# A change to a kernel

A Trainium2 kernel in raw Bass. Each change is traced through the code before it is run; then its result is given, and at the end why.

## The inputs

From the reference program:

~~~python
D_MODEL = 1024
BATCH = 1
SEQ = 256
DEPTH = 1
HEAD_DIM = 64
QBLOCK = 128
EPS = 1e-5
SWA_HEADS = 8
SWA_KV_HEADS = 2
SWA_WINDOW = 128
DIFF_HEADS = 4
NSA_HEADS = 8
NSA_KV_HEADS = 2
CMP_BLOCK = 32
CMP_STRIDE = 16
CMP_HIDDEN = 256
SEL_BLOCK = 64
SEL_TOPN = 16
SEL_QCHUNK = 32
NSA_WINDOW = 512
BRANCH_WIDTH = 512
N_BRANCHES = 3
N_EXPERTS = 32
TOP_K = 4
D_EXPERT = D_MODEL
SWIGLU_LIMIT = 7.0
SWIGLU_ALPHA = 1.702
MOE_BLOCK = 128
A_Q = SWA_HEADS * HEAD_DIM
A_KV = SWA_KV_HEADS * HEAD_DIM
B_QK = DIFF_HEADS * 2 * HEAD_DIM
B_V = DIFF_HEADS * 2 * HEAD_DIM
C_Q = NSA_HEADS * HEAD_DIM
C_KV = NSA_KV_HEADS * HEAD_DIM
NSA_GATES = NSA_HEADS * 3
MERGE_GATES = N_BRANCHES * D_MODEL
IN_SPLITS = (A_Q, A_KV, A_KV, B_QK, B_QK, B_V, C_Q, C_KV, C_KV, C_KV, C_KV, C_KV, C_KV, NSA_GATES, MERGE_GATES)
IN_WIDTH = sum(IN_SPLITS)
DEPTH_2 = 2
GRID_W = 64
CTX_LEN = 256
N_MOD = 9
D_FF = 2816
NA_HEADS = 8
NA_HEAD_DIM = 64
NA_WIDTH = NA_HEADS * NA_HEAD_DIM
NA_KH = 8
NA_KW = 16
def setup_inputs(seed=0):
    out = dict(first_inputs(seed))
    for name, value in second_inputs(seed + 1).items():
        if name != "x":
            out[name + "_2"] = value
    return out
def setup_inputs(seed=0):
    import zlib
    import numpy as np
    out = dict(_drawn_inputs(seed))
    spreads = {}
    factors = {'b_in': 3.574,
     'sinks': 7.095,
     'diff_lambda': 5.343,
     'cmp_pos': 5.94,
     'cmp_b1': 8.0,
     'cmp_b2': 8.0,
     'router_b': 3.652,
     'exp_b1': 8.0,
     'exp_b2': 8.0,
     'mod_b_2': 3.183,
     'norm_g_2': 3.962,
     'na_rpb_2': 8.0,
     'final_g_2': 2.865}
    for name, (base, spread) in spreads.items():
        noise = np.random.default_rng([zlib.crc32(name.encode()), seed]).standard_normal(out[name].shape)
        drawn = base * np.exp(spread * noise) if base else spread * noise
        out[name] = jnp.asarray(drawn.astype(out[name].dtype))
    for name, factor in factors.items():
        out[name] = (out[name] * factor).astype(out[name].dtype)
    return out
~~~

## The kernel

This version passes the check below. Parts that the changes do not touch are left out, as marked.

~~~python
from contextlib import ExitStack
import numpy as np
import concourse.bass as bass
from concourse import mybir
# ... lines 5 to 10 stand in the diff
P = 128
D = 1024
T = 256
DC = D // P
TB = T // P
EPS1, EPS2 = 1e-5, 1e-6
HD = 64
N_EXPERTS, TOP_K = 32, 4
LIMIT, ALPHA = 7.0, 1.702
NCMP = (T - 32) // 16 + 1
LAM_INIT = 0.8 - 0.6 * 1.0
NEG = -1e30
FF = 2816
FC = FF // P
N_MOD = 9
GRID_W, ROWS = 64, T // 64
# ... lines 27 to 30 left out
Z_V = [Z_VA, Z_VB, Z_VB + 1, Z_VB + 2, Z_VB + 3, Z_VSL, Z_VWN]
# ... lines 32 to 37 stand in the diff
VECS = [
    ("c", DC), ("mod_b", 6 * DC), ("norm1", DC), ("norm2", DC), ("b_in", Z_ALL), ("final1", DC),
# ... lines 40 to 44 left out
VEC_AT = {}
# ... lines 46 to 52 left out
CONST_AT = {}
# ... lines 54 to 58 left out
ATT = [(kind, blk, g) for kind in ("swa", "slc", "win", "diff") for blk in range(TB) for g in range(2)]
NA_STEPS = [(blk, pair) for blk in range(TB) for pair in range(4)]
MODS = [(1, 0, g, 1) for g in range(6)] + [(2, layer, g, 2 if (layer, g) < (0, 5) else 1)
# ... lines 62 to 67 stand in the diff
    return [6 + s // 4 for s in range(lo, hi) if s % 4 == 3]
class Plan:
    def __init__(self):
        self.units, self.n_units = {}, 0
        self.slots, self.stream = {}, []
# ... lines 73 to 85 stand in the diff
            self.slots[name].append(len(self.stream))
            if k + 2 < k_chunks:
                self.n_slot_signals += 1
# ... lines 89 to 96 stand in the diff
            self.mod_at.append(len(self.stream))
            self.n_mod_slots += 1
            self.released[len(self.stream)] = ("mods", self.n_mod_slots)
            k = 2 * ((self.n_mod_slots - 1) % 4)
            self.stream.append(("mod_w" if block_ == 1 else "mod_w_2", layer, k, 2, g * D, D))
def make_plan():
# ... lines 103 to 107 left out
    for n, (c0, nc_) in enumerate(Z_PASSES):
# ... lines 109 to 137 left out
    while p.n_units % 4:
        p.unit("pad")
        p.n_pad = p.n_units
    p.moe_unit, p.moe_slot, p.moe_signals = p.n_units, len(p.stream), p.n_slot_signals
# ... lines 142 to 171 stand in the diff
            p.unit("na_scores0")
            for s in range(len(NA_STEPS)):
                if s + 1 < len(NA_STEPS):
                    p.unit(f"na_scores{s + 1}")
                p.unit(f"na_turn{s}")
# ... lines 177 to 188 stand in the diff
    for n, (_, _, _, conds) in enumerate(MODS):
        mine = [(at + c) % MOD_SUMS for c in range(conds)]
        buffers.append(mine)
        earlier.append([holder[b] for b in mine])
# ... lines 193 to 197 left out
PLAN = make_plan()
U = PLAN.units
# ... lines 200 to 202 left out
        self.eng, self.sem, self.n, self.per_turn, self.turn, self.first = eng, sem, 0, 0, None, 0
# ... lines 204 to 212 left out
        self.turn, self.per_turn, self.first = turn, per_turn, self.n
# ... lines 214 to 216 left out
def build(nc, ins, out):
    with ExitStack() as ctx:
        def sb(name, shape, dt=F32):
            return ctx.enter_context(nc.sbuf_tensor(name, shape, dt))
        sems = {}
        def sem(name):
# ... lines 223 to 232 stand in the diff
        cs2 = sb("cs2", [P, DC, 2])
        mod1 = sb("mod1", [P, 6, DC])
        mod2 = sb("mod2", [P, 2, N_MOD, DC, 2])
        mod_sums = sb("mod_sums", [P, MOD_SUMS, D])
        stats = sb("stats", [P, 4, len(ATT), 4])
# ... lines 238 to 243 stand in the diff
            at, width = VEC_AT[name]
            v = vecs[:, at:at + width]
            return v
        def const(name):
            at, width = CONST_AT[name]
            return consts[:, at:at + width]
        ident, ones, before = const("ident"), const("ones"), const("before")
        def area(at, *dims):
            n = int(np.prod(dims))
            assert at + n <= ARENA, (at, n)
            v = arena[:, at:at + n]
            if len(dims) == 2:
                v = v.rearrange("p (a b) -> p a b", a=dims[0])
            if len(dims) == 3:
                v = v.rearrange("p (a b c) -> p a b c", a=dims[0], b=dims[1])
            return v
# ... lines 260 to 273 left out
        cT = area(0, DC, T)
# ... lines 275 to 277 left out
        at = 6144
# ... lines 279 to 283 left out
        for name in ("g", "u", "sig"):
            moe[name] = (at, DC * CAP)
            at += DC * CAP
        assert at <= ARENA
# ... lines 288 to 295 stand in the diff
        pool_band = area(12288, TB, 4, T)
# ... lines 297 to 299 left out
        pool_mapped = area(2048, TB, 512)
# ... lines 301 to 306 stand in the diff
        psum_free = [sem(f"psum_free{i}") for i in range(4)]
        dve_steps = sem("dve_steps")
        def unit(u):
            return psum[:, u % 4, :]
        def open_unit(pe, u, turn=None, per_turn=0, free=None):
            n = u // 4
            if turn is not None:
                pe.wait_ge((free or psum_free)[u % 4], turn * (per_turn // 4) + n)
            elif n:
                pe.wait_ge((free or psum_free)[u % 4], n)
        def await_unit(eng, u, turn=None, per_turn=0, full=None):
            eng.wait_ge(full or psum_full, u + 1 if turn is None else turn * per_turn + (u + 1))
        def await_freed(eng, u, turn=None, per_turn=0, free=None):
# ... lines 320 to 341 stand in the diff
                    kind, n = MOE_RELEASE[j - RING]
                    if kind == "units":
                        sp.wait_ge(full, turn * 16 + (units + n))
                    else:
                        sp.wait_ge(used, turn * 18 + (signals + n))
# ... lines 347 to 357 left out
        landed_x = [sem(f"slot_landed_x{i}") for i in range(RING)]
        def many(eng):
            eng.wait_ge(sem("count_ready"), 1)
            return eng.value_load(count_max[0:1, 0:1], min_val=0, max_val=T)
        @block.sync
# ... lines 363 to 383 stand in the diff
                    kind, n = MOE_RELEASE[j + RING]
                    if kind == "units":
                        sp.wait_ge(psum_full, i * 16 + (PLAN.moe_unit + n - 16))
                    else:
                        sp.wait_ge(slots_used, i * 18 + (PLAN.moe_signals + n - 18))
                load_pairs(sp, i, PLAN.moe_slot, PLAN.moe_signals, PLAN.moe_unit, psum_full, slots_used, landed, 0,
                           before_turn)
            with sp.If(many(sp) > CAP):
                sp.wait_ge(psum_full, PLAN.moe_unit + 16 * PAIRS)
                def pair(sp, i, turn):
# ... lines 394 to 399 left out
                    for j, (name, e, k, half) in enumerate(MOE_SLOTS):
                        if j >= RING:
# ... lines 402 to 404 left out
                            else:
                                sp.wait_ge(used_x, turn * 18 + (18 + n))
                        else:
                            before_turn(j)
                        src = ins[name][i * 2 + e].rearrange("(k p) n -> p k n", p=P)[:, k:k + 2, half * D:(half + 1) * D]
                        sp.dma_start(slot_ap(PLAN.moe_slot + j), src).then_inc(
# ... lines 411 to 425 stand in the diff
        @block.gpsimd
        def _(pool):
            pool.wait_ge(sem("rpb_landed"), 16 * ROWS)
# ... lines 429 to 435 stand in the diff
        def _(act):
            act.dma_start(vecs[:, :], ins["vecs"]).then_inc(sem("vecs_landed"), 16)
            act.dma_start(consts[:, :], ins["consts"]).then_inc(sem("consts_landed"), 16)
            act.dma_start(xT[:, :, :], ins["xT"].rearrange("(k p) t -> p k t", p=P)).then_inc(sem("x_landed"), 16)
# ... lines 440 to 447 left out
            def norm(n, src, squares):
                act.activation(squares, src, ACT.Square).then_inc(sem("squares_ready"), 1)
                await_freed(act, U[f"norm{n}"])
                act.activation(rstd[:, 1, :], rstd[:, 0, :], ACT.Sqrt).then_inc(sem("root_ready"), 1)
# ... lines 452 to 515 left out
            act.wait_ge(sem("x_ready"), 1)
# ... lines 517 to 532 left out
            def experts(turn, u0, full, free, x):
# ... lines 534 to 549 left out
                for e in range(2):
                    ready(10 + e)
                    act.activation(moe_buf(("yN", e))[0:CAP, :], un(10 + e)[0:CAP, :], ACT.Copy).then_inc(
# ... lines 553 to 555 left out
            with act.If(many(act) > CAP):
# ... lines 557 to 587 stand in the diff
                act.activation(vnat2[:, 2 * n:2 * n + 2, :], unit(u).rearrange("p (b c) -> p b c", b=2),
                               ACT.Copy).then_inc(psum_free[u % 4], 1)
            u = U["pool_map"]
            await_unit(act, u)
            act.activation(pool_mapped, unit(u).rearrange("p (b c) -> p b c", b=2), ACT.Copy).then_inc(
# ... lines 593 to 611 left out
            u = U["na_oturn"]
# ... lines 613 to 636 stand in the diff
            def gemm(name, k_chunks, n_chunks, operands):
                slots, u0 = PLAN.slots[name], U[name]
                n_units = sum(-(-n // 4) for _, _, n in operands)
                for u in range(n_units):
                    open_unit(pe, u0 + u)
                for k in range(k_chunks):
# ... lines 643 to 647 left out
                    for rhs, c0, n in operands:
                        for j in range(n):
                            mm = pe.matmul(unit(u + j // 4)[:, (j % 4) * T:(j % 4 + 1) * T],
                                           w[:, k % 2, (c0 + j) * P:(c0 + j + 1) * P], rhs(k),
                                           start=(k == 0 and j % 2 == 0), stop=(k == k_chunks - 1),
                                           skip_group_check=True)
                            if k == k_chunks - 1 and (j % 4 == 3 or j == n - 1):
                                mm.then_inc(psum_full, 1)
# ... lines 656 to 661 stand in the diff
                pe.wait_ge(sem("mod_partials"), n + 1)
                open_unit(pe, u)
                for c in range(conds):
                    for j in range(DC):
                        at = j * conds + c
                        mm = pe.matmul(unit(u)[:, at:at + 1], mod_sums[:, MOD_BUFFERS[n][c], j * P:(j + 1) * P],
                                       ones[:, 0:1], start=True, stop=True)
                mm.then_inc(psum_full, 1)
            def norm(n, squares):
                pe.wait_ge(sem("squares_ready"), n + 1)
                u = U[f"norm{n}"]
                open_unit(pe, u)
                for k in range(DC):
                    mm = pe.matmul(unit(u)[:, 0:T], ones, squares[:, k, :], start=(k == 0), stop=(k == DC - 1))
# ... lines 676 to 683 stand in the diff
            norm(0, hT)
            pe.wait_ge(sem("h_ready"), 1)
# ... lines 686 to 806 left out
            pe.wait_ge(sem("h_ready"), 2)
# ... lines 808 to 835 left out
            def experts(turn, u0, s_base, signals, full, free, used, land, x):
                def opened(k):
                    open_unit(pe, u0 + k, turn, 16, free)
                def freed(k):
                    await_freed(pe, u0 + k, turn, 16, free)
                def expert_gemm(j0, k_unit, rhs):
                    opened(k_unit)
# ... lines 843 to 849 stand in the diff
                        for n in range(DC):
                            mm = pe.matmul(u[:, n * P:n * P + CAP], w[:, k % 2, n * P:(n + 1) * P], rhs[:, k, :],
                                           start=(k == 0 and n % 4 == 0), stop=(k == DC - 1),
                                           skip_group_check=True)
# ... lines 854 to 898 left out
            with pe.If(many(pe) > CAP):
                for q in range(4):
                    pe.wait_ge(psum_free[q], (PLAN.moe_unit + 16 * PAIRS) // 4)
                pe.sem_inc(full_x, 16)
                pe.sem_inc(used_x, 18)
                rounds_loop(pe, lambda eng, i, turn: experts(turn, 16, 0, 18, full_x, free_x, used_x, landed_x, "_x"))
# ... lines 905 to 931 stand in the diff
                for b in range(2):
                    for c in range(4):
                        at = (2 * n + b) * P
# ... lines 935 to 955 left out
            def na_scores(s):
# ... lines 957 to 959 left out
                for j in range(2):
                    rows = slice(64 * j, 64 * j + 64)
                    mm = pe.matmul(unit(u)[:, 512 * j:512 * j + 512], z2q[rows, pair, blk * P:(blk + 1) * P],
                                   z2k[rows, pair, :], start=True, stop=True)
# ... lines 964 to 970 stand in the diff
                    na_scores(s + 1)
# ... lines 972 to 996 left out
            mm.then_inc(psum_full, 1)
# ... lines 998 to 1016 stand in the diff
# ... lines 1017 to 1020 left out
            def chunks(u, n=4, width=T):
                return unit(u)[:, 0:n * width].rearrange("p (c t) -> p c t", c=n)
            def free(ins_, u):
                ins_.then_inc(psum_free[u % 4], 1)
            def finish(ins_, u, done):
                free(ins_, u)
                await_freed(dve, u)
                dve.sem_inc(sem(done), 1)
# ... lines 1029 to 1060 left out
                last.then_inc(sem("mod_slots_used"), 1)
                dve.wait_ge(sem("mod_slots_used"), i + 1)
# ... lines 1063 to 1092 left out
            def norm(n, src, dst, scale, shift, eps):
                u = U[f"norm{n}"]
                await_unit(dve, u)
                free(dve.tensor_scalar(rstd[:, 0, :], unit(u)[:, 0:T], 1.0 / D, eps, ALU.mult, ALU.add), u)
                dve.wait_ge(sem("root_ready"), n + 1)
                link(dve.reciprocal(rstd[:, 0, :], rstd[:, 1, :]))
                link(dve.tensor_tensor(dst, src, rstd[:, 0:1, :].broadcast_to([P, DC, T]), ALU.mult))
                for k in range(DC):
                    if shift is None:
                        last = dve.tensor_scalar(dst[:, k, :], dst[:, k, :], scale[:, k:k + 1], None, ALU.mult)
# ... lines 1103 to 1108 stand in the diff
                for i in range(8 + 4 * n, 12 + 4 * n):
# ... lines 1110 to 1260 left out
            def add_to(dst, u0, gate):
                for k in range(DC):
                    u = u0 + k // 4
                    if k % 4 == 0:
                        await_unit(dve, u)
                    last = dve.scalar_tensor_tensor(dst[:, k, :], unit(u)[:, (k % 4) * T:(k % 4 + 1) * T],
                                                    gate[:, k:k + 1], dst[:, k, :], ALU.mult, ALU.add)
                    if k == 3:
                        free(last, u)
                return last, u
# ... lines 1271 to 1388 left out
            last.then_inc(sem("x_ready"), 1)
# ... lines 1390 to 1428 stand in the diff
                last = dve.tensor_scalar(cat[:, 4 + g, :], unit(u)[:, g * T:(g + 1) * T],
# ... lines 1430 to 1443 left out
            for s in range(len(NA_STEPS)):
# ... lines 1445 to 1450 left out
                await_unit(dve, u)
                free(dve.tensor_tensor(na_o[:, blk, P * pair:P * pair + P].rearrange("p (h d) -> p h d", h=2),
# ... lines 1453 to 1462 stand in the diff
                await_freed(dve, U["conv1"] + half)
                await_unit(dve, u)
# ... lines 1465 to 1477 left out
            await_freed(dve, U["conv0"])
            await_freed(dve, U["conv0"] + 1)
# ... lines 1480 to 1486 stand in the diff
    c = {}
# ... lines 1488 to 1514 left out
def kernel(**inputs):
# ... lines 1516 to 1528 left out
        at = np.cumsum([512, 128, 128, 512, 512, 512, 512, 128, 128, 128, 128, 128, 128, 24])
# ... lines 1530 to 1552 left out
    first = GRID_W - 1 - np.arange(GRID_W)
# ... lines 1554 to 1567 left out
    for name, v in arrays.items():
        arrays[name] = v = np.ascontiguousarray(v)
        ins[name] = nc.dram_tensor(f"in_{name}", v.shape, mybir.dt.from_np(v.dtype), kind="ExternalInput").ap()
# ... lines 1571 to 1574 left out
~~~

## The check

Each version is built for the chip and then run in the instruction-level simulator with its race detector on. The run must end, and the outputs must be finite and agree with the reference within bounds. A version can fail by a data race, a semaphore race, a deadlock, NaN or inf, wrong values, a read of memory that it has not written, or a refusal by the build. The simulator fills memory that was never written with NaN and refuses most reads of bytes that still belong to an earlier tile.

## Change 1, to the kernel above

~~~diff
--- before.py
+++ after.py
@@ -5,6 +5,7 @@
 ALU = mybir.AluOpType
 ACT = mybir.ActivationFunctionType
 F32 = mybir.dt.float32
+F32R = mybir.dt.float32r
 BF16 = mybir.dt.bfloat16
 I32 = mybir.dt.int32
 AX_X = mybir.AxisListType.X
@@ -32,6 +33,9 @@
 Z_PASSES = [(0, 8), (8, 8), (16, 8), (24, 5)]
 RING = 12
 SLOT = 2 * D
+RING2, HIGHS = 8, 4
+FFN_PASSES = ((0, 8), (8, 8), (16, 6))
+FFNS = [(0, 0), (0, 1), (1, 0), (2, 0), (3, 0)]
 CAP = 96
 ROUNDS = -(-T // CAP)
 PAIRS = N_EXPERTS // 2
@@ -62,6 +66,10 @@
                                            for layer in range(2) for g in range(N_MOD)]
 MOD_SUMS = 3
 ATT_MOD_SLOTS = [4 * N_MOD * s // len(ATT) for s in range(len(ATT) + 1)]
+L1_MODS = 6 + N_MOD
+MOE_SLOTS = [("exp_w1", e, k, half) for e in range(2) for half in range(2) for k in range(0, DC, 2)] + \
+            [("exp_w2", e, k, 0) for e in range(2) for k in range(0, DC, 2)]
+MOE_RELEASE = [("units", 4 + j // 4 + 1) if j % 4 == 3 else ("slots", j // 4 * 3 + j % 4 + 1) for j in range(24)]
 def mod_unit(n):
     return f"mod{n}"
 def mods_ending(lo, hi):
@@ -73,13 +81,25 @@
         self.released = {}
         self.n_slot_signals = 0
         self.mod_at, self.n_mod_slots = [], 0
+        self.place, self.landing, self.before = [], [], []
+        self.holder, self.times, self.places = {}, {}, RING
+        self.split_at, self.split_no = [], {}
+    def placed(self):
+        while len(self.place) < len(self.stream):
+            s = len(self.place)
+            self.next = (self.next + 1) % self.places if s else 0
+            self.place.append(self.next)
+            self.before.append(self.holder.get(self.next))
+            self.times[self.next] = self.times.get(self.next, 0) + 1
+            self.landing.append(self.times[self.next])
+            self.holder[self.next] = s
     def unit(self, name, n=1):
         self.units[name] = self.n_units
         self.n_units += n
     def load(self, name, sources):
         self.slots[name] = len(self.stream)
         self.stream += sources
-    def gemm(self, name, tensor, index, k_chunks, col0, cols, n_units, mods_between=0):
+    def gemm(self, name, tensor, index, k_chunks, col0, cols, n_units, mods_between=0, split=False):
         self.unit(name, n_units)
         self.slots[name] = []
         for k in range(0, k_chunks, 2):
@@ -89,8 +109,11 @@
                 self.released[len(self.stream)] = ("slots", self.n_slot_signals)
             else:
                 self.released[len(self.stream)] = ("units", self.n_units)
+            if split:
+                self.split_no[len(self.stream)] = len(self.split_at)
+                self.split_at.append(len(self.stream))
             self.stream.append((tensor, index, k, 2, col0, cols))
-            self.mod_slots(mods_between)
+            self.mod_slots(min(mods_between, 4 * len(MODS) - self.n_mod_slots))
     def mod_slots(self, n):
         for _ in range(n):
             block_, layer, g, _ = MODS[self.n_mod_slots // 4]
@@ -142,30 +165,35 @@
     p.n_units += 16 * PAIRS
     p.stream += [None] * (24 * PAIRS)
     p.n_slot_signals += 18 * PAIRS
-    for s in range(len(p.stream) - RING, len(p.stream)):
-        p.released[s] = ("experts", 0)
+    for j in range(24):
+        kind, n = MOE_RELEASE[j]
+        base = p.moe_unit + 16 * (PAIRS - 1) if kind == "units" else p.moe_signals + 18 * (PAIRS - 1)
+        p.released[len(p.stream) - 24 + j] = (kind, base + n)
+    p.placed()
+    p.places = RING2
+    p.next = RING2 - 1
     p.unit("norm2")
-    for f in range(4):
-        sets = 2 if f == 0 else 1
-        if f == 0:
-            p.unit("norm3")
-            p.unit("norm4")
-        else:
-            p.unit(f"norm{(7, 8, 10)[f - 1]}")
+    p.unit("norm3")
+    for e, (f, _) in enumerate(FFNS):
+        if e >= 2:
+            p.unit(f"norm{(7, 8, 10)[e - 2]}")
         for ab in range(2):
-            for n, (c0, nc_) in enumerate(((0, 8), (8, 8), (16, 6))):
-                layer1 = f == 0 and ab == 0
-                p.gemm(f"ffn{f}_{'ab'[ab]}{n}", "ffn_w13", f, DC, ab * FF + c0 * P, nc_ * P, 2 * sets,
-                       mods_between=3 if layer1 else 0)
-                if layer1:
-                    for m in range(3):
-                        p.unit(mod_unit(6 + N_MOD + 3 * n + m))
-        p.gemm(f"ffn{f}_out", "ffn_w2", f, FC, 0, D, 2 * sets)
-        if f == 0:
-            p.unit("norm5")
+            for n, (c0, nc_) in enumerate(FFN_PASSES):
+                p.gemm(f"ffn{e}_{'ab'[ab]}{n}", "ffn_w13", f, DC, ab * FF + c0 * P, nc_ * P, 2,
+                       mods_between=1 if e < 2 else 0, split=True)
+                if e == 0 or (e, ab, n) == (1, 0, 0):
+                    p.unit(mod_unit(L1_MODS + (3 * ab + n if e == 0 else N_MOD - 1)))
+        if e < 2:
+            p.unit(f"norm{4 + e}")
+        p.gemm(f"ffn{e}_out", "ffn_w2", f, FC, 0, D, 2, mods_between=1 if e < 2 else 0, split=True)
+        if e == 0:
+            p.unit(mod_unit(L1_MODS + 6))
+            p.unit(mod_unit(L1_MODS + 7))
+        if e == 1:
+            p.gemm("even_qk", "even_w_in", 0, DC, 0, D, 2, split=True)
+            p.gemm("even_vu", "even_w_in", 0, DC, D, D, 2, split=True)
             p.unit("norm6")
-            p.gemm("even_qk", "even_w_in", 0, DC, 0, D, 3)
-            p.gemm("even_vu", "even_w_in", 0, DC, D, D, 3)
+            p.gemm("even_ctx", "even_w_in", 0, DC, 512, D, 2, split=True)
             p.unit("na_vturn", 2)
             p.unit("pool_map")
             p.unit("pool_out")
@@ -177,12 +205,13 @@
                 p.unit(f"na_out{s}")
             p.unit("na_oturn")
             p.gemm("even_out", "even_w_out", 0, DC, 0, D, 2)
-        if f == 2:
+        if e == 3:
             p.unit("norm9")
             for n in range(3):
-                p.gemm(f"conv{n}", "conv_w_in", 0, DC, n * D, D, 2)
+                p.gemm(f"conv{n}", "conv_w_in", 0, DC, n * D, D, 2, split=True)
             p.gemm("conv_out", "conv_w_out", 0, DC, 0, D, 2)
     p.unit("norm11")
+    p.placed()
     return p
 def mod_buffers():
     at, holder, buffers, earlier = 0, [None] * MOD_SUMS, [], []
@@ -223,10 +252,14 @@
             if name not in sems:
                 sems[name] = ctx.enter_context(nc.semaphore(name))
             return sems[name]
+        def sb_at(name, shape, dt, offset):
+            return nc.alloc_sbuf_tensor_at(name, shape, dt, offset=offset)
+        ring_at = -(-nc.sbuf_base // 32) * 32
         ring = sb("ring", [P, RING, SLOT])
         vecs = sb("vecs", [P, VEC_COLS])
         consts = sb("consts", [P, CONST_COLS])
         xT = sb("xT", [P, DC, T])
+        hT_at = -(-nc.sbuf_base // 32) * 32
         hT = sb("hT", [P, DC, T])
         rstd = sb("rstd", [P, 2, T])
         cs = sb("cs", [P, DC])
@@ -238,6 +271,7 @@
         small = sb("small", [P, 512])
         count_max = sb("count_max", [P, 1], I32)
         ARENA = 19456
+        arena_at = -(-nc.sbuf_base // 32) * 32
         arena = sb("arena", [P, ARENA])
         psum = ctx.enter_context(nc.psum_tensor("psum", [P, 4, 1024], F32))
         def vec(name, *dims):
@@ -288,8 +322,7 @@
         def moe_buf(key, a=None):
             at_, n = moe[key]
             return area(at_, n) if a is None else area(at_, a, n // a)
-        hC = area(2048, DC, T)
-        hm = area(4096, 2, FC, T)
+        hm = area(4096, FC, T)
         rpb = area(15360, TB * 8, T)
         z2q, z2k, z2v, z2u = area(4096, 4, T), area(5120, 4, 2 * T), area(7168, 4, 2 * T), area(9216, 4, T)
         vnat2 = area(10240, 4, 512)
@@ -301,6 +334,12 @@
         na_o = area(3072, TB, 512)
         conv_b, conv_c, conv_y = area(4096, DC, T), area(6144, DC, T), area(8192, DC, T)
         conv_z = area(10240, DC, T + 2)
+        w_low = sb_at("w_low", [P, RING2, SLOT], F32R, ring_at)
+        w_high = sb_at("w_high", [P, HIGHS, SLOT], F32R, ring_at + 4 * RING2 * SLOT)
+        h_low = sb_at("h_low", [P, DC, T], F32R, hT_at)
+        h_high = sb_at("h_high", [P, DC, T], F32R, arena_at + 4 * 2048)
+        m_low = sb_at("m_low", [P, FC, T], F32R, arena_at + 4 * 4096)
+        m_high = sb_at("m_high", [P, FC, T], F32R, arena_at + 4 * (4096 + FC * T))
         landed = [sem(f"slot_landed{i}") for i in range(RING)]
         slots_used = sem("slots_used")
         psum_full = sem("psum_full")
@@ -320,22 +359,26 @@
             n = u // 4 + 1
             eng.wait_ge((free or psum_free)[u % 4], n if turn is None else turn * (per_turn // 4) + n)
         def await_slot(pe, s):
-            pe.wait_ge(landed[s % RING], 16 * (s // RING + 1))
+            pe.wait_ge(landed[PLAN.place[s]], 16 * PLAN.landing[s])
+        def await_release(eng, s):
+            kind, n = PLAN.released[s]
+            eng.wait_ge({"slots": slots_used, "units": psum_full, "mods": sem("mod_slots_used")}[kind], n)
         def slot_ap(s, rows=2, cols=D):
-            return ring[:, s % RING, 0:rows * cols].rearrange("p (k n) -> p k n", k=rows)
+            return ring[:, PLAN.place[s], 0:rows * cols].rearrange("p (k n) -> p k n", k=rows)
+        def high_ap(m, cols):
+            return w_high[:, m % HIGHS, 0:2 * cols].rearrange("p (k n) -> p k n", k=2)
+        def low_ap(s, cols):
+            return w_low[:, PLAN.place[s], 0:2 * cols].rearrange("p (k n) -> p k n", k=2)
+        def ahead_of(name):
+            last = PLAN.slots[name][-1]
+            later = [s for s in PLAN.split_at if s > last][:HIGHS]
+            return (later[-1] if later else last) + 1
         def source(entry):
             name, index, k0, rows, c0, cols = entry
             t = ins[name][index]
             return t.rearrange("(k p) n -> p k n", p=P)[:, k0:k0 + rows, c0:c0 + cols]
         moe_end = PLAN.moe_slot + 24 * PAIRS
         block = ctx.enter_context(nc.Block())
-        MOE_SLOTS = [("exp_w1", e, k, half) for e in range(2) for half in range(2) for k in range(0, DC, 2)] + \
-                    [("exp_w2", e, k, 0) for e in range(2) for k in range(0, DC, 2)]
-        GEMM_UNITS = [(4, 1), (5, 1), (6, 1), (7, 1), (8, 1), (9, 1)]
-        MOE_RELEASE = []
-        for j in range(24):
-            gemm, k = divmod(j, 4)
-            MOE_RELEASE.append(("units", GEMM_UNITS[gemm][0] + 1) if k == 3 else ("slots", gemm * 3 + k + 1))
         def load_pairs(sp, turn, base_slot, signals, units, full, used, land, land_base, first_waits):
             for j, (name, e, k, half) in enumerate(MOE_SLOTS):
                 if j >= RING:
@@ -363,21 +406,13 @@
         def _(sp):
             def stream(s0, s1):
                 for s in range(s0, s1):
-                    if s >= RING:
-                        kind, n = PLAN.released[s - RING]
-                        if kind == "slots":
-                            sp.wait_ge(slots_used, n)
-                        elif kind == "units":
-                            sp.wait_ge(psum_full, n)
-                        elif kind == "mods":
-                            sp.wait_ge(sem("mod_slots_used"), n)
+                    if PLAN.before[s] is not None:
+                        await_release(sp, PLAN.before[s])
                     entry = PLAN.stream[s]
-                    sp.dma_start(slot_ap(s, entry[3], entry[5]), source(entry)).then_inc(landed[s % RING], 16)
+                    sp.dma_start(slot_ap(s, entry[3], entry[5]), source(entry)).then_inc(landed[PLAN.place[s]], 16)
             stream(0, PLAN.moe_slot)
             def ahead(j):
-                s = PLAN.moe_slot + j - RING
-                kind, n = PLAN.released[s]
-                sp.wait_ge(slots_used if kind == "slots" else psum_full, n)
+                await_release(sp, PLAN.moe_slot + j - RING)
             load_pairs(sp, 0, PLAN.moe_slot, PLAN.moe_signals, PLAN.moe_unit, psum_full, slots_used, landed, 0, ahead)
             with sp.Fori(1, PAIRS) as i:
                 def before_turn(j, i=i):
@@ -411,15 +446,7 @@
                             landed_x[(PLAN.moe_slot + j) % RING], 16)
                 rounds_loop(sp, pair)
                 sp.wait_ge(full_x, 16 + 16 * PAIRS * (ROUNDS - 1))
-            for s in range(moe_end, moe_end + RING):
-                kind, n = MOE_RELEASE[s - moe_end + RING]
-                if kind == "units":
-                    sp.wait_ge(psum_full, PLAN.moe_unit + 16 * (PAIRS - 1) + n)
-                else:
-                    sp.wait_ge(slots_used, PLAN.moe_signals + 18 * (PAIRS - 1) + n)
-                entry = PLAN.stream[s]
-                sp.dma_start(slot_ap(s, entry[3], entry[5]), source(entry)).then_inc(landed[s % RING], 16)
-            stream(moe_end + RING, len(PLAN.stream))
+            stream(moe_end, len(PLAN.stream))
             sp.wait_ge(sem("h_ready"), N_NORMS)
             sp.dma_start(out.rearrange("(k p) t -> p k t", p=P), hT[:, :, :]).then_inc(sem("stored"), 16)
             sp.wait_ge(sem("stored"), 16)
@@ -429,7 +456,7 @@
             mask = const("col_mask")[:, None, :].broadcast_to([P, TB * 8 * ROWS, GRID_W])
             view = area(15360, TB * 8 * ROWS, GRID_W)
             pool.tensor_tensor(view, view, mask, ALU.add).then_inc(sem("rpb_masked"), 1)
-            pool.wait_ge(sem("x_ready"), 6)
+            pool.wait_ge(sem("x_ready"), 7)
             pool.memset(conv_z[:, :, 0:1], 0.0).then_inc(sem("conv_edges"), 1)
             pool.memset(conv_z[:, :, T + 1:T + 2], 0.0).then_inc(sem("conv_edges"), 1)
         @block.scalar
@@ -557,31 +584,73 @@
                 rounds_loop(act, lambda eng, i, turn: experts(turn, 16, full_x, free_x, "_x"))
             act.wait_ge(sem("x_ready"), 2)
             norm(2, xT[:, :, :], hT[:, :, :])
-            def ffn(f, sets):
-                for n, (c0, nc_) in enumerate(((0, 8), (8, 8), (16, 6))):
-                    for t in range(sets):
-                        for half in range(2):
-                            u = U[f"ffn{f}_a{n}"] + 2 * t + half
-                            k = min(4, nc_ - 4 * half)
-                            await_unit(act, u)
-                            act.activation(hm[:, t, c0 + 4 * half:c0 + 4 * half + k, :],
-                                           unit(u)[:, 0:k * T].rearrange("p (c t) -> p c t", c=k),
-                                           ACT.Silu).then_inc(psum_free[u % 4], 1)
+            highs = [0]
+            def high_parts(until):
+                while highs[0] < len(PLAN.split_at) and PLAN.split_at[highs[0]] < until:
+                    m = highs[0]
+                    s = PLAN.split_at[m]
+                    cols = PLAN.stream[s][5]
+                    if m < HIGHS:
+                        await_release(act, max(q for q in range(moe_end) if PLAN.place[q] == RING2 + m))
+                    else:
+                        await_release(act, PLAN.split_at[m - HIGHS])
+                    await_slot(act, s)
+                    act.activation(high_ap(m, cols), slot_ap(s, 2, cols), ACT.Copy).then_inc(sem("w_high_ready"), 1)
+                    highs[0] += 1
+            def split_h(n):
+                act.wait_ge(sem("h_whole"), n - 2)
+                act.activation(h_high[:, :, :], hT[:, :, :], ACT.Copy).then_inc(sem("h_high_ready"), 1)
+            def ffn(e, before_out=None):
+                for n, (c0, nc_) in enumerate(FFN_PASSES):
+                    name = f"ffn{e}_a{n}"
+                    high_parts(ahead_of(name))
+                    for half in range(2):
+                        u = U[name] + half
+                        k = min(4, nc_ - 4 * half)
+                        await_unit(act, u)
+                        act.activation(hm[:, c0 + 4 * half:c0 + 4 * half + k, :],
+                                       unit(u)[:, 0:k * T].rearrange("p (c t) -> p c t", c=k),
+                                       ACT.Silu).then_inc(psum_free[u % 4], 1)
+                for n, (c0, nc_) in enumerate(FFN_PASSES):
+                    name = f"ffn{e}_b{n}"
+                    high_parts(ahead_of(name))
+                    for half in range(2):
+                        k = min(4, nc_ - 4 * half)
+                        c = c0 + 4 * half
+                        await_freed(act, U[name] + half)
+                        act.activation(m_high[:, c:c + k, :], hm[:, c:c + k, :], ACT.Copy).then_inc(
+                            sem("m_high_ready"), 1)
+                if before_out:
+                    before_out()
+                high_parts(ahead_of(f"ffn{e}_out"))
+            high_parts(PLAN.split_at[HIGHS])
             act.wait_ge(sem("h_ready"), 3)
             norm(3, xT[:, :, :], hT[:, :, :])
-            act.wait_ge(sem("ctx_landed"), 16)
-            norm(4, cT, hC)
-            ffn(0, 2)
-            act.wait_ge(sem("x_ready"), 3)
+            split_h(3)
+            def norm_ctx():
+                act.wait_ge(sem("ctx_landed"), 16)
+                norm(4, cT, hT[:, :, :])
+                split_h(4)
+            def norm_tokens():
+                act.wait_ge(sem("x_ready"), 3)
+                norm(5, xT[:, :, :], hT[:, :, :])
+                split_h(5)
+            ffn(0, norm_ctx)
+            ffn(1, norm_tokens)
+            def projected(name, *parts):
+                high_parts(ahead_of(name))
+                for half, (dst, scale) in enumerate(parts):
+                    u = U[name] + half
+                    await_unit(act, u)
+                    act.activation(dst, unit(u).rearrange("p (c t) -> p c t", c=4), ACT.Copy, scale=scale).then_inc(
+                        psum_free[u % 4], 1)
+            projected("even_qk", (z2q, HD ** -0.5), (z2k[:, :, 0:T], 1.0))
+            projected("even_vu", (z2v[:, :, 0:T], 1.0), (z2u, 1.0))
+            act.wait_ge(sem("x_ready"), 4)
             act.dma_start(pool_band, ins["pool_band"]).then_inc(sem("band_landed"), 16)
-            norm(5, xT[:, :, :], hT[:, :, :])
-            norm(6, cT, hC)
-            for u, dst, scale in ((U["even_qk"], z2q, HD ** -0.5), (U["even_qk"] + 1, z2k[:, :, 0:T], 1.0),
-                                  (U["even_qk"] + 2, z2k[:, :, T:2 * T], 1.0), (U["even_vu"], z2v[:, :, 0:T], 1.0),
-                                  (U["even_vu"] + 1, z2u, 1.0), (U["even_vu"] + 2, z2v[:, :, T:2 * T], 1.0)):
-                await_unit(act, u)
-                act.activation(dst, unit(u).rearrange("p (c t) -> p c t", c=4), ACT.Copy, scale=scale).then_inc(
-                    psum_free[u % 4], 1)
+            norm(6, cT, hT[:, :, :])
+            split_h(6)
+            projected("even_ctx", (z2k[:, :, T:2 * T], 1.0), (z2v[:, :, T:2 * T], 1.0))
             for n in range(2):
                 u = U["na_vturn"] + n
                 await_unit(act, u)
@@ -613,24 +682,22 @@
             await_unit(act, u)
             act.activation(cat[:, 0:4, :], unit(u).rearrange("p (c t) -> p c t", c=4), ACT.Copy).then_inc(
                 psum_free[u % 4], 1)
-            act.wait_ge(sem("x_ready"), 4)
-            norm(7, xT[:, :, :], hT[:, :, :])
-            ffn(1, 1)
-            act.wait_ge(sem("x_ready"), 5)
-            norm(8, xT[:, :, :], hT[:, :, :])
-            ffn(2, 1)
-            act.wait_ge(sem("x_ready"), 6)
+            for n, e in ((7, 2), (8, 3)):
+                act.wait_ge(sem("x_ready"), n - 2)
+                norm(n, xT[:, :, :], hT[:, :, :])
+                split_h(n)
+                ffn(e)
+            act.wait_ge(sem("x_ready"), 7)
             norm(9, xT[:, :, :], hT[:, :, :])
+            split_h(9)
             for n, dst in enumerate((conv_b, conv_c)):
-                for half in range(2):
-                    u = U[f"conv{n}"] + half
-                    await_unit(act, u)
-                    act.activation(dst[:, 4 * half:4 * half + 4, :], unit(u).rearrange("p (c t) -> p c t", c=4),
-                                   ACT.Copy).then_inc(psum_free[u % 4], 1)
-            act.wait_ge(sem("x_ready"), 7)
+                projected(f"conv{n}", (dst[:, 0:4, :], 1.0), (dst[:, 4:8, :], 1.0))
+            high_parts(ahead_of("conv2"))
+            act.wait_ge(sem("x_ready"), 8)
             norm(10, xT[:, :, :], hT[:, :, :])
-            ffn(3, 1)
-            act.wait_ge(sem("x_ready"), 8)
+            split_h(10)
+            ffn(4)
+            act.wait_ge(sem("x_ready"), 9)
             norm(11, xT[:, :, :], hT[:, :, :])
         @block.tensor
         def _(pe):
@@ -656,6 +723,31 @@
                         u += -(-n // 4)
                     if k % 2 == 1 and k != k_chunks - 1:
                         mm.then_inc(slots_used, 1)
+            def split_gemm(name, k_chunks, n_chunks, high, low, parts_ready=None):
+                slots, u0 = PLAN.slots[name], U[name]
+                for half in range(2):
+                    open_unit(pe, u0 + half)
+                for k in range(k_chunks):
+                    s = slots[k // 2]
+                    if k % 2 == 0:
+                        pe.wait_ge(sem("w_split"), PLAN.split_no[s] + 1)
+                    if parts_ready and k % 4 == 0:
+                        parts_ready(k // 4)
+                    wh, wl = high_ap(PLAN.split_no[s], n_chunks * P), low_ap(s, n_chunks * P)
+                    for j in range(n_chunks):
+                        dst = unit(u0 + j // 4)[:, (j % 4) * T:(j % 4 + 1) * T]
+                        cols = slice(j * P, (j + 1) * P)
+                        first, last = k == 0 and j % 2 == 0, k == k_chunks - 1
+                        pe.matmul(dst, wh[:, k % 2, cols], high[:, k, :], start=first, stop=False,
+                                  skip_group_check=True)
+                        pe.matmul(dst, wh[:, k % 2, cols], low[:, k, :], start=False, stop=False,
+                                  skip_group_check=True)
+                        mm = pe.matmul(dst, wl[:, k % 2, cols], high[:, k, :], start=False, stop=last,
+                                       skip_group_check=True)
+                        if last and j in (3, n_chunks - 1):
+                            mm.then_inc(psum_full, 1)
+                    if k % 2 == 1 and k != k_chunks - 1:
+                        mm.then_inc(slots_used, 1)
             def mod_sum(n):
                 conds = MODS[n][3]
                 u = U[mod_unit(n)]
@@ -676,8 +768,6 @@
                 mm.then_inc(psum_full, 1)
             def h_rhs(k):
                 return hT[:, k, :]
-            def c_rhs(k):
-                return hC[:, k, :]
             pe.wait_ge(sem("consts_landed"), 16)
             mod_sum(0)
             mod_sum(1)
@@ -843,7 +933,7 @@
                     u = unit(u0 + k_unit)
                     for k in range(DC):
                         j = j0 + k // 2
-                        slot = (PLAN.moe_slot + j) % RING
+                        slot = PLAN.place[PLAN.moe_slot + j]
                         if k % 2 == 0:
                             pe.wait_ge(land[slot], turn * 32 + 16 * ((s_base + j) // RING + 1))
                         w = slot_ap(PLAN.moe_slot + j)
@@ -905,27 +995,34 @@
                 for q in range(4):
                     pe.wait_ge(free_x[q], 4 + 4 * PAIRS * (ROUNDS - 1))
             norm(2, hT)
-            def ffn(f, sets):
-                rhs = [h_rhs, c_rhs][:sets]
+            def ffn(e, norm_between=None):
                 for ab in range(2):
-                    for n, (c0, nc_) in enumerate(((0, 8), (8, 8), (16, 6))):
-                        gemm(f"ffn{f}_{'ab'[ab]}{n}", DC, nc_, [(r, 0, nc_) for r in rhs])
-                        if f == 0 and ab == 0:
-                            for m in range(3):
-                                mod_sum(6 + N_MOD + 3 * n + m)
-                pe.wait_ge(sem("ffn_hidden"), f + 1)
-                gemm(f"ffn{f}_out", FC, DC, [(lambda k, t=t: hm[:, t, k, :], 0, DC) for t in range(sets)])
+                    for n, (c0, nc_) in enumerate(FFN_PASSES):
+                        split_gemm(f"ffn{e}_{'ab'[ab]}{n}", DC, nc_, h_high, h_low)
+                        if e == 0:
+                            mod_sum(L1_MODS + 3 * ab + n)
+                        if (e, ab, n) == (1, 0, 0):
+                            mod_sum(L1_MODS + N_MOD - 1)
+                if norm_between is not None:
+                    norm(norm_between, hT)
+                split_gemm(f"ffn{e}_out", FC, DC, m_high, m_low,
+                           lambda n: pe.wait_ge(sem("ffn_hidden"), 6 * e + n + 1))
+                if e == 0:
+                    mod_sum(L1_MODS + 6)
+                    mod_sum(L1_MODS + 7)
             norm(3, hT)
-            norm(4, hC)
+            pe.wait_ge(sem("h_ready"), 4)
+            ffn(0, 4)
             pe.wait_ge(sem("h_ready"), 5)
-            ffn(0, 2)
-            norm(5, hT)
-            norm(6, hC)
+            ffn(1, 5)
+            pe.wait_ge(sem("h_ready"), 6)
+            split_gemm("even_qk", DC, DC, h_high, h_low)
+            split_gemm("even_vu", DC, DC, h_high, h_low)
+            norm(6, hT)
             pe.wait_ge(sem("h_ready"), 7)
-            gemm("even_qk", DC, DC, [(h_rhs, 0, 8), (c_rhs, 4, 4)])
-            gemm("even_vu", DC, DC, [(h_rhs, 0, 8), (c_rhs, 0, 4)])
+            split_gemm("even_ctx", DC, DC, h_high, h_low)
             await_freed(pe, U["even_vu"])
-            await_freed(pe, U["even_vu"] + 2)
+            await_freed(pe, U["even_ctx"] + 1)
             for n in range(2):
                 u = U["na_vturn"] + n
                 open_unit(pe, u)
@@ -964,7 +1061,7 @@
                 mm.then_inc(psum_full, 1)
             await_freed(pe, U["even_qk"])
             await_freed(pe, U["even_qk"] + 1)
-            await_freed(pe, U["even_qk"] + 2)
+            await_freed(pe, U["even_ctx"])
             na_scores(0)
             for s in range(len(NA_STEPS)):
                 if s + 1 < len(NA_STEPS):
@@ -998,19 +1095,19 @@
             await_freed(pe, u)
             await_freed(pe, U["pool_out"])
             gemm("even_out", DC, DC, [(lambda k: cat[:, k, :], 0, DC)])
-            for f in (1, 2):
-                norm(6 + f, hT)
-                pe.wait_ge(sem("h_ready"), 7 + f)
-                ffn(f, 1)
+            for e in (2, 3):
+                norm(5 + e, hT)
+                pe.wait_ge(sem("h_ready"), 6 + e)
+                ffn(e)
             norm(9, hT)
             pe.wait_ge(sem("h_ready"), 10)
             for n in range(3):
-                gemm(f"conv{n}", DC, DC, [(h_rhs, 0, DC)])
+                split_gemm(f"conv{n}", DC, DC, h_high, h_low)
             pe.wait_ge(sem("conv_ready"), 1)
             gemm("conv_out", DC, DC, [(lambda k: conv_y[:, k, :], 0, DC)])
             norm(10, hT)
             pe.wait_ge(sem("h_ready"), 11)
-            ffn(3, 1)
+            ffn(4)
             norm(11, hT)
         @block.vector
         def _(dve):
@@ -1103,6 +1200,10 @@
                     else:
                         last = dve.tensor_scalar(dst[:, k, :], dst[:, k, :], scale[:, k:k + 1], shift[:, k:k + 1],
                                                  ALU.mult, ALU.add)
+                if 3 <= n <= 10:
+                    last.then_inc(sem("h_whole"), 1)
+                    dve.wait_ge(sem("h_high_ready"), n - 2)
+                    last = dve.tensor_tensor(h_low[:, :, :], dst, h_high[:, :, :].bitcast(F32), ALU.subtract)
                 last.then_inc(sem("h_ready"), 1)
             norm(0, xT[:, :, :], hT[:, :, :], mod1[:, 1, :], mod1[:, 0, :], EPS1)
             for n, (c0, nc_) in enumerate(Z_PASSES):
@@ -1390,39 +1491,62 @@
             dve.wait_ge(sem("x_ready"), 2)
             norm(2, xT[:, :, :], xT[:, :, :], vec("final1"), None, EPS1)
             def norm2(n, layer, which, t=0):
-                src, dst = ((xT[:, :, :], hT[:, :, :]), (cT, hC))[t]
-                norm(n, src, dst, mod2[:, layer, 3 * which + 1, :, t], mod2[:, layer, 3 * which, :, t], EPS2)
-            def ffn(f, sets, layer, which):
-                if f == 0:
-                    for n in range(N_MOD):
-                        for i in range(4):
-                            mod_slot(4 * (6 + N_MOD + n) + i)
-                        if n % 3 == 2:
-                            for m in range(n - 2, n + 1):
-                                modulation(6 + N_MOD + m)
-                for n, (c0, nc_) in enumerate(((0, 8), (8, 8), (16, 6))):
-                    for t in range(sets):
-                        for half in range(2):
-                            k = min(4, nc_ - 4 * half)
-                            u = U[f"ffn{f}_b{n}"] + 2 * t + half
-                            dst = hm[:, t, c0 + 4 * half:c0 + 4 * half + k, :]
-                            await_freed(dve, U[f"ffn{f}_a{n}"] + 2 * t + half)
-                            await_unit(dve, u)
-                            last = dve.tensor_tensor(dst, chunks(u, k), dst, ALU.mult)
-                            if (n, t, half) != (2, sets - 1, 1):
-                                free(last, u)
-                finish(last, u, "ffn_hidden")
-                for t in range(sets):
-                    last, u = add_to((xT, cT)[t], U[f"ffn{f}_out"] + 2 * t, mod2[:, layer, 3 * which + 2, :, t])
-                    if t != sets - 1:
-                        free(last, u)
-                finish(last, u, "x_ready")
+                norm(n, (xT[:, :, :], cT)[t], hT[:, :, :], mod2[:, layer, 3 * which + 1, :, t],
+                     mod2[:, layer, 3 * which, :, t], EPS2)
+            lows, mods_done, at = [0], [4 * L1_MODS], [moe_end]
+            def low_parts(until):
+                for s in range(at[0], until):
+                    if s in PLAN.split_no:
+                        m, cols = PLAN.split_no[s], PLAN.stream[s][5]
+                        dve.wait_ge(sem("w_high_ready"), m + 1)
+                        dve.tensor_tensor(low_ap(s, cols), slot_ap(s, 2, cols), high_ap(m, cols).bitcast(F32),
+                                          ALU.subtract).then_inc(sem("w_split"), 1)
+                    elif mods_done[0] < len(PLAN.mod_at) and PLAN.mod_at[mods_done[0]] == s:
+                        mod_slot(mods_done[0])
+                        mods_done[0] += 1
+                at[0] = max(at[0], until)
+            def ffn(e, layer, which, between=None):
+                t = FFNS[e][1]
+                for n in range(len(FFN_PASSES)):
+                    low_parts(ahead_of(f"ffn{e}_a{n}"))
+                    if e == 0:
+                        modulation(L1_MODS + n)
+                    if (e, n) == (1, 0):
+                        modulation(L1_MODS + N_MOD - 1)
+                for n, (c0, nc_) in enumerate(FFN_PASSES):
+                    low_parts(ahead_of(f"ffn{e}_b{n}"))
+                    for half in range(2):
+                        k = min(4, nc_ - 4 * half)
+                        u = U[f"ffn{e}_b{n}"] + half
+                        dst = hm[:, c0 + 4 * half:c0 + 4 * half + k, :]
+                        await_freed(dve, U[f"ffn{e}_a{n}"] + half)
+                        await_unit(dve, u)
+                        free(dve.tensor_tensor(dst, chunks(u, k), dst, ALU.mult), u)
+                    for half in range(2):
+                        k = min(4, nc_ - 4 * half)
+                        c = c0 + 4 * half
+                        dve.wait_ge(sem("m_high_ready"), 6 * e + 2 * n + half + 1)
+                        dve.tensor_tensor(m_low[:, c:c + k, :], hm[:, c:c + k, :],
+                                          m_high[:, c:c + k, :].bitcast(F32), ALU.subtract).then_inc(
+                            sem("ffn_hidden"), 1)
+                    if e == 0:
+                        modulation(L1_MODS + 3 + n)
+                if between:
+                    between()
+                low_parts(ahead_of(f"ffn{e}_out"))
+                finish(*add_to((xT, cT)[t], U[f"ffn{e}_out"], mod2[:, layer, 3 * which + 2, :, t]), "x_ready")
+                if e == 0:
+                    modulation(L1_MODS + 6)
+                    modulation(L1_MODS + 7)
             dve.wait_ge(sem("h_ready"), 3)
+            low_parts(PLAN.split_at[HIGHS - 1] + 1)
             norm2(3, 0, 0)
-            norm2(4, 0, 0, 1)
-            ffn(0, 2, 0, 0)
-            norm2(5, 0, 1)
+            ffn(0, 0, 0, lambda: norm2(4, 0, 0, 1))
+            ffn(1, 0, 0, lambda: norm2(5, 0, 1))
+            low_parts(ahead_of("even_qk"))
+            low_parts(ahead_of("even_vu"))
             norm2(6, 0, 1, 1)
+            low_parts(ahead_of("even_ctx"))
             u = U["pool_out"]
             await_unit(dve, u)
             for g in range(4):
@@ -1453,10 +1577,13 @@
                                        chunks(u, 2, HD), wide(stats[:, 2, s, 0:2], HD), ALU.mult), u)
             finish(*add_to(xT, U["even_out"], mod2[:, 0, 5, :, 0]), "x_ready")
             norm2(7, 0, 2)
-            ffn(1, 1, 0, 2)
+            ffn(2, 0, 2)
             norm2(8, 1, 0)
-            ffn(2, 1, 1, 0)
+            ffn(3, 1, 0)
             norm2(9, 1, 1)
+            low_parts(ahead_of("conv0"))
+            low_parts(ahead_of("conv1"))
+            low_parts(ahead_of("conv2"))
             dve.wait_ge(sem("conv_edges"), 2)
             for half in range(2):
                 u = U["conv2"] + half
@@ -1480,7 +1607,7 @@
             dve.tensor_tensor(conv_y, conv_y, conv_b, ALU.mult).then_inc(sem("conv_ready"), 1)
             finish(*add_to(xT, U["conv_out"], mod2[:, 1, 5, :, 0]), "x_ready")
             norm2(10, 1, 2)
-            ffn(3, 1, 1, 2)
+            ffn(4, 1, 2)
             norm(11, xT[:, :, :], hT[:, :, :], vec("final2"), None, EPS2)
 def shape_constants():
     q = np.arange(P)
~~~

### Trace

1. Hunks in order.
 - Constants: F32R, RING2=8, HIGHS=4, FFN_PASSES, five FFNS; the MoE tables become global.
 - Plan: `place`, `landing`, `before`, `split_no`, reordered FFN units.
 - SBUF: aliases w_low over ring slots 0-7, w_high over slots 8-11, h_low over hT, h_high and m_low/m_high in the arena.
 - Helpers: slots looked up through PLAN.place.
 - SP: one post-MoE stream. Pool: x_ready 7.
 - ACT: high_parts, split_h, new ffn. PE: split_gemm, even_ctx.
 - DVE: low_parts, h_low, m_low, layer-1 modulations spread out.

2. Do the aliases collide? In arena floats, cT is 0-2047, h_high 2048-4095, hm and m_low 4096-9727 (22*256=5632), m_high 9728-15359, and rpb starts at 15360. They meet exactly. w_high starts 4*8*2048=65536 bytes past ring_at, which is slot 8. low_ap and slot_ap have the same `0:2*cols` layout, so the subtraction is exactly in place. No space is added.

3. Are places right at the switch? Up to moe_end, `next` runs modulo 12, so `place` equals s%12 and `before` is s-12, as the MoE loops assume (24 is twice 12). Then `p.next = RING2 - 1` makes the first later slot place 0. Its landing count is one above the last MoE use. Each such DMA waits for `released` of the last MoE holder: for j=23, 4+5+1=10 units over moe_unit+16*(PAIRS-1), and for j=12, 10 signals over the base. These match the removed formulas. `next` is never read at s=0.

4. Can ACT write w_high 0-3 over live MoE weights? For m<4 it waits for the last q<moe_end in place 8+m, and it has already passed x_ready 2. A later m waits for split m-4, released by slots_used or psum_full, both raised by PE's last matmul reading that chunk. This closes at `await_release(act, PLAN.split_at[m - HIGHS])`.

5. Is each chunk ordered? The DMA lands, ACT waits for it and raises w_high_ready, DVE waits m+1 and overwrites the slot, w_split rises, and PE waits split_no+1. The next DMA into that place waits for PE's release. Every link is a completion semaphore.

6. Does looking ahead deadlock? After ffn0_a0, `ahead_of` reaches the four splits of a1. With one mod slot after each split, the fourth is 8 stream entries past a0's last split s, so its DMA needs s released, meaning a0 complete. PE can finish a0 without the Silu, since its two units need only older frees. Entry s+7 replaces mod slot s-1, which DVE has consumed earlier in its order. Across even_out: ctx's last is s, even_out takes s+1..s+4, ffn2_a0 s+5..s+8. The last needs only s. conv_out has the same distances. At the end `later` is empty and the bound is last+1.

7. Modulation counts: L1_MODS is 15, so 60 mod slots precede. Six passes add 24, ffn0_out 11, ffn1_a0 1, giving 96=4*24, where `min` stops. Mods 15-20 end with each pass. 21 and 22 end within ffn0_out. Mod 23 gets three slots there and one after ffn1_a0's first split. PE sums them in plan order. DVE's look-ahead includes the mod entry after each last split, so mod_partials can arrive. Mod 23 reuses mod 20's buffer, which was summed and modulated before `between`. The body of mod_slot is left out; this rests on the printed order.

8. PSUM turns in ffn0: b2a, b2b, mod20, norm4, outa, outb, mod21, mod22. norm4 needs mod19 freed (DVE did so after b1), outa needs b2a, mod21 needs mod20, mod22 needs norm4. All are freed before DVE waits for the out units. In ffn1, a0 needs outa and outb freed, and mod23 needs mod21; DVE modulates 21 right after add_to. Without mods, b2 needs b0 freed, which DVE did. No cycle.

9. Accumulation flags: a unit spans two 2 KiB banks of two 256-column chunks. At k=0, j=0 starts and clears the bank, its next two products add; j=1 has start=False on clear bits, overwrites, then adds. The Trainium skill's PSUM page states exactly this rule. For six chunks psum_full rises at j=3 and j=5, two units.

10. Does norm4's squares write hit hT while PE reads h_low? ACT has passed `await_freed(act, U[name] + half)` for both halves of b2, so those matmuls are complete. norm5 is guarded alike. norm6 follows both even_vu units. norm10 follows x_ready 8. h_high is written only after h_whole, later still.

11. Hidden activations: DVE multiplies and frees; ACT copies hm to m_high; DVE waits 6e+2n+half+1, which also orders its own read of hm. The VectorE page warns that the pipeline drain does not order such a read; here the cross-engine wait does. ffn_hidden reaches 6e+6; PE waits 6e+1 at k=0, 6e+6 at k=20, chunks 20-21. The next ffn's Silu overwrites m_low only after await_unit of its a0, queued behind PE's out gemm.

12. norm: h_whole and h_high_ready use n-2 for n=3..10, 1 to 8. The subtraction waits for ACT, so DVE's writes of hT are ordered before it. h_ready stays n+1, and the final 12 is unchanged.

13. x_ready: ffn0 3, ffn1 4, even_out 5, ffn2 6, ffn3 7, conv_out 8, ffn4 9. ACT waits 3 for norm5, 4 for norm6, 5 and 6 for norms 7 and 8, then 7, 8, 9. Pool's 7 puts the conv_z edges after ffn3's m_high use. The pool_band DMA (12288-14335) follows 4, after ffn1_out.

14. Values: even_ctx takes columns 512-1535, K then V, into z2k and z2v's second halves. PE awaits even_vu, even_ctx+1, then even_qk, even_qk+1, even_ctx. pool_mapped and na_o reuse h_high after even_ctx. The context FFN uses condition t=1 of layer 0. High*high + high*low + low*high drops only low*low, so precision holds.

15. Legality: every F32R matmul operand is written through an F32R view by ACT or DVE, and subtractions read high parts as F32. ACT and DVE may write SBUF. Whether alloc_sbuf_tensor_at accepts overlap with a live tensor is not shown; the offsets are computed for exactly that.

16. Nothing traced fails. The riskiest access is ACT's w_high write over live parts, closed by `await_release(act, PLAN.split_at[m - HIGHS])`. What remains is the builder's view of overlapping F32R tensors and the unseen mod_slot body. The forecast is a pass.

Verdict before the run: it passes the check (chance of passing: 77 in 100).

### Result

The version passed the check.

## Why change 1 passed

A near version was refused by the build:

~~~text
AssertionError: SBUF tensor w_low_49 offset=1121 not aligned to 32
  line 1699, in kernel: build(nc, ins, out)
  line 337, in build: w_low = sb_at("w_low", [P, RING2, SLOT], F32R, ring_at)
  line 256, in sb_at: return nc.alloc_sbuf_tensor_at(name, shape, dt, offset=offset)
~~~

From that version to this one:

~~~diff
--- before.py
+++ after.py
@@ -255,10 +255,10 @@
         def sb_at(name, shape, dt, offset):
             return nc.alloc_sbuf_tensor_at(name, shape, dt, offset=offset)
-        ring_at = nc.sbuf_base
+        ring_at = -(-nc.sbuf_base // 32) * 32
         ring = sb("ring", [P, RING, SLOT])
         vecs = sb("vecs", [P, VEC_COLS])
         consts = sb("consts", [P, CONST_COLS])
         xT = sb("xT", [P, DC, T])
-        hT_at = nc.sbuf_base
+        hT_at = -(-nc.sbuf_base // 32) * 32
         hT = sb("hT", [P, DC, T])
         rstd = sb("rstd", [P, 2, T])
@@ -272,5 +272,5 @@
         count_max = sb("count_max", [P, 1], I32)
         ARENA = 19456
-        arena_at = nc.sbuf_base
+        arena_at = -(-nc.sbuf_base // 32) * 32
         arena = sb("arena", [P, ARENA])
         psum = ctx.enter_context(nc.psum_tensor("psum", [P, 4, 1024], F32))
~~~

The place most easily broken was the start of the six aliases. `w_low` and `w_high` take offsets from `ring_at`, `h_low` from `hT_at`, and the remaining three from `arena_at`. Each base is read from `nc.sbuf_base` just before the tensor it must cover. In the near version `ring_at = nc.sbuf_base` passed 1121 straight to `alloc_sbuf_tensor_at`, and the assertion refused it: 1121 is 35*32+1.

`-(-nc.sbuf_base // 32) * 32` rounds up, giving 36*32 = 1152 for that base. The deciding rule, a multiple of 32, comes from the message. The SBUF page asks only for a multiple of the element size, 4 bytes for fp32, which 1121 also misses.

The message names only `w_low`, the first alias. Whether `hT_at` or `arena_at` would have been refused unrounded was not run.

Rounding must also hit the real tensors, because `low_ap(s, cols)` and `slot_ap(s, 2, cols)` are meant as the same bytes, and `w_high` as slots 8 to 11. The printed code does not show where `sb` places a tensor. The pass makes it likely that `sb` rounds the same way, since shifted aliases would mix up weights. The later offsets are multiples of 32: 65536 bytes per slot group is 8*2048*4, and 8192, 16384 and 38912 in the arena.

On a chip. No chip run of this version is shown, and a pass in the simulator leaves that open.

The trace in hindsight. The order of splits, slots and releases in steps 3 to 6 and the modulation counts in step 7 recount correctly, and they close the data hazards of the reused ring. Step 2 took `ring_at` as the start of `ring` without working the rounding or asking about alignment, the point on which the near version failed. Step 15 said that acceptance of overlap by `alloc_sbuf_tensor_at` was not shown and leaned on "the offsets are computed for exactly that"; that was a guess. The result settles that the builder accepts these overlapping float32r tensors and that the checker sees no race through them. Step 7 also rested on the left-out body of `mod_slot`, which the pass supports in the simulator only.

To carry over. When a change lays an alias over an existing SBUF tensor by explicit offset, work out the base in bytes, test it against the allocator's alignment (32 here), and check that the rounded base is where the covered tensor really starts.
